# A change to a kernel

A Trainium2 kernel in raw Bass. Each change is traced through the code before it is run; then its result is given, and at the end why.

## The inputs

From the reference program:

~~~python
D_MODEL = 1024
BATCH = 1
SEQ = 256
DEPTH = 2
N_HEADS = 8
N_KV_HEADS = 2
HEAD_DIM = 64
ATTN_WIDTH = N_HEADS * HEAD_DIM
KV_WIDTH = N_KV_HEADS * HEAD_DIM
WINDOW = 128
BLOCK = 128
ROPE_DIM = HEAD_DIM // 4
ROPE_THETA = 500000.0
CONV_WIDTH = D_MODEL - ATTN_WIDTH
CONV_K = 3
MIX_WIDTH = ATTN_WIDTH + CONV_WIDTH
IN_WIDTH = ATTN_WIDTH + 2 * KV_WIDTH + 3 * CONV_WIDTH
SPLITS = (ATTN_WIDTH, ATTN_WIDTH + KV_WIDTH, ATTN_WIDTH + 2 * KV_WIDTH,
          ATTN_WIDTH + 2 * KV_WIDTH + CONV_WIDTH, ATTN_WIDTH + 2 * KV_WIDTH + 2 * CONV_WIDTH)
N_EXPERT_GROUPS = 4
EXPERTS_PER_GROUP = 8
N_EXPERTS = N_EXPERT_GROUPS * EXPERTS_PER_GROUP
TOP_K = 2
D_EXPERT = 512
MOE_BLOCK = 256
EPS = 1e-6
NEG_INF = -1e30
HEAD_DIM_2 = 128
ATTN_WIDTH_2 = N_HEADS * HEAD_DIM_2
IDX_HEADS = 16
IDX_DIM = 64
TOPK_MAX = 256
Q_BLOCK = 128
D_RNN = 1408
RNN_BLOCKS = 16
RNN_BLOCK_DIM = D_RNN // RNN_BLOCKS
CONV_WIDTH_2 = 4
LRU_C = 8.0
ROPE_THETA_2 = 10000.0
NORM_EPS = 1e-6
def setup_inputs(seed=0):
    out = dict(first_inputs(seed))
    for name, value in second_inputs(seed + 1).items():
        if name != "x":
            out[name + "_2"] = value
    return out
def setup_inputs(seed=0):
    import zlib
    import numpy as np
    out = dict(_drawn_inputs(seed))
    spreads = {}
    factors = {'attn_sink': 8.0,
     'norm_conv_out': 3.192,
     'b_router_group': 6.436,
     'b_router_expert': 4.127,
     'norm_g_2': 2.76,
     'conv_b_2': 3.291,
     'b_rg_2': 8.0,
     'b_ig_2': 8.0,
     'final_g_2': 2.78}
    for name, (base, spread) in spreads.items():
        noise = np.random.default_rng([zlib.crc32(name.encode()), seed]).standard_normal(out[name].shape)
        drawn = base * np.exp(spread * noise) if base else spread * noise
        out[name] = __import__('jax').numpy.asarray(drawn.astype(out[name].dtype))
    for name, factor in factors.items():
        out[name] = (out[name] * factor).astype(out[name].dtype)
    return out
~~~

## The kernel

This version passes the check below. Parts that the changes do not touch are left out, as marked.

~~~python
from contextlib import ExitStack
import numpy as np
import concourse.bass as bass
from concourse import mybir
F32 = mybir.dt.float32
F32R = mybir.dt.float32r
I32 = mybir.dt.int32
ALU = mybir.AluOpType
ACT = mybir.ActivationFunctionType
AX = mybir.AxisListType
P = 128
SEQ = 256
NT = SEQ // P
D = 1024
KD = D // P
# ... lines 16 to 24 left out
CW = D - QW
ROT1 = 8
GROUPS = 4
PER_GROUP = 8
NE = GROUPS * PER_GROUP
DE = 512
FE = DE // P
SLOTS = 64
ROUNDS = SEQ // SLOTS
ROUTER_W = GROUPS + NE
HD2 = 128
IH = 16
ID = 64
TOPK = min(256, SEQ // 4)
RNN = 1408
RT = RNN // P
# ... lines 41 to 49 left out
MB2 = MA2 + D
# ... lines 51 to 120 left out
class Steps:
# ... lines 122 to 134 left out
    def settle(self):
        if self.last is not None:
            self.eng.wait_ge(*self.last)
def program(nc, x_in, cols_in, rows_in, rope1_in, gains_in, router_in, w_in, w_out, w_gate, w_up, w_down,
            positions, w_in2, w_lru, w_oa, w_or, w_o, out):
    with ExitStack() as ctx:
        def sem(name):
            return ctx.enter_context(nc.semaphore(name))
        ring = ctx.enter_context(nc.sbuf_tensor("ring", [P, RING2, SLOT_F], F32))
        x = ctx.enter_context(nc.sbuf_tensor("x", [P, NT, D], F32))
        h = ctx.enter_context(nc.sbuf_tensor("h", [P, NT, D], F32))
# ... lines 146 to 150 left out
        zeros = ctx.enter_context(nc.sbuf_tensor("zeros", [P, P], F32))
        before = ctx.enter_context(nc.sbuf_tensor("before", [P, P], F32))
        iota_i = ctx.enter_context(nc.sbuf_tensor("iota_i", [P, SLOTS], I32))
        iota_f = ctx.enter_context(nc.sbuf_tensor("iota_f", [P, SLOTS], F32))
        cols = ctx.enter_context(nc.sbuf_tensor("cols", [P, DEPTH, NCOLS], F32))
        rows = ctx.enter_context(nc.sbuf_tensor("rows", [P, DEPTH * (ROUTER_W + HEADS) + INV2], F32))
        gain = ctx.enter_context(nc.sbuf_tensor("gain", [P, D], F32))
# ... lines 158 to 171 left out
        with nc.sbuf_tensor("work", [P, WORK], F32) as work:
            pass
        top = {}
        def carve(phase, *shape):
            n = int(np.prod(shape))
            at = top.get(phase, 0)
            top[phase] = at + n
            assert top[phase] <= WORK, (phase, top[phase])
            v = work[:, at:at + n]
            if len(shape) == 2:
                v = v.rearrange("p (a b) -> p a b", a=shape[0])
            if len(shape) == 3:
                v = v.rearrange("p (a b c) -> p a b c", a=shape[0], b=shape[1])
            return v
        window = carve("keep1", NT, SEQ)
        cos1 = carve("keep1", NROPE1)
        sin1 = carve("keep1", NROPE1)
        w_router = carve("keep1", KD, ROUTER_W)
        router_gain = carve("keep1", KD)
        top["mix1"] = top["moe"] = top["keep1"]
        qkv = carve("mix1", NT, QW + 2 * KVW)
        kswap = carve("mix1", NT, KVW)
        rt1 = carve("mix1", 4, NROPE1)
        qT1 = carve("mix1", HEADS // 2, SEQ)
        kT1 = carve("mix1", 2, SEQ)
        gb = carve("mix1", 4, SEQ)
        gc = carve("mix1", 4, SEQ)
        cu = carve("mix1", 4, SEQ + 2)
        yc = carve("mix1", 4, SEQ)
        yc_t = carve("mix1", SEQ)
        yT = carve("mix1", KD, SEQ)
        sq = carve("mix1", KD, SEQ)
# ... lines 204 to 209 stand in the diff
        hidT = carve("moe", FE * P)
# ... lines 211 to 216 stand in the diff
        y_hi, y_lo = y[:, 0], y[:, 1]
        extra = work[:, WORK - EXTRA * SLOT_F:].rearrange("p (a b) -> p a b", a=EXTRA)
        assert top["moe"] <= WORK - EXTRA * SLOT_F
        gain_second = work[:, 0:D]
        assert top["keep1"] >= D
        def gathered(half):
            return xg[:, half * KD // 2:(half + 1) * KD // 2].rearrange("p a b -> p (a b)")
        xr = carve("b2", RT, SEQ + TAPS2 - 1)
        top["b2"] += -top["b2"] % 8
        at_xc = top["b2"]
        xc = carve("b2", RT, SEQ)
        ra = carve("b2", RT, SEQ)
        at_ui = top["b2"]
        ui = carve("b2", RT, SEQ)
        qT = carve("b2", HEADS, SEQ)
        at_kT = top["b2"]
        kT = carve("b2", HEADS, SEQ)
        roped_at = top["b2"]
        roped = carve("b2", 4, 512)
        bias2 = carve("b2", 3 * P)
        iw = carve("b2", NT, IH)
        top["idx"] = roped_at
        relu = carve("idx", 2, 512)
        wk = carve("idx", 2, 3 * P)
        top["att"] = 0
        s2 = carve("att", 2, 3 * P)
        pT2 = carve("att", 2, 3 * P)
        assert top["att"] <= RT * (SEQ + 3)
# ... lines 245 to 252 left out
        def over_work(*parts):
            got, over = [], 0
            with ExitStack() as once:
                for name, at, *shape in parts:
                    if at > over:
                        once.enter_context(nc.sbuf_tensor(f"below_{name}", [P, at - over], F32))
                    got.append(once.enter_context(nc.sbuf_tensor(name, [P, *shape], F32R)))
                    over = at + int(np.prod(shape))
            return got
# ... lines 262 to 268 stand in the diff
        stream = ctx.enter_context(nc.sbuf_tensor("stream", [P, KD, 2, SEQ], F32R))
        hT_hi, hT_lo = stream[:, :, 0], stream[:, :, 1]
        w_hi = ctx.enter_context(nc.sbuf_tensor("w_hi", [P, CHUNKS, 512], F32R))
        w_lo = ctx.enter_context(nc.sbuf_tensor("w_lo", [P, CHUNKS, 512], F32R))
        banks = [ctx.enter_context(nc.psum_tensor(f"bank{b}", [P, 512], F32)) for b in range(BANKS)]
        psum_full = [sem(f"psum_full_{b}") for b in range(BANKS)]
        psum_read = [sem(f"psum_read_{b}") for b in range(BANKS)]
        x_loaded = [sem(f"x_loaded_{t}") for t in range(NT)]
        rope1_loaded = sem("rope1_loaded")
# ... lines 278 to 298 left out
        assign_ready = sem("assign_ready")
        trips_ready = sem("trips_ready")
        q_first_half = sem("q_first_half")
        angles_ready = sem("angles_ready")
        tables2_ready = sem("tables2_ready")
        lam_in = sem("lam_in")
        lam_exp = sem("lam_exp")
        decay_ready = sem("decay_ready")
        out_stored = sem("out_stored")
# ... lines 308 to 314 stand in the diff
        hT_lo_ready = sem("hT_lo_ready")
        chunk_hi = sem("chunk_hi")
        chunk_lo = sem("chunk_lo")
        chunk_used = sem("chunk_used")
        conv2_done = sem("conv2_done")
        tanh_ready = sem("tanh_ready")
        tanh_used = sem("tanh_used")
        root_ready = sem("root_ready")
        hidden_ready = sem("hidden_ready")
# ... lines 324 to 361 left out
        B2_PIECES = ([("in", Q2, 512), ("in", Q2 + 512, 512), ("in", K2, 512), ("in", K2 + 512, 512)]
# ... lines 363 to 368 left out
                     + [(kind, c0 + c, 256) for c in range(0, D, 256) for kind, c0 in (("in", MB2), ("or", 0))]
                     + [(kind, c0 + c, 256) for c in range(0, D, 256) for kind, c0 in (("in", MA2), ("oa", 0))]
# ... lines 371 to 409 left out
        MARKED0 = [sum(chunks_of(z) - (SPLIT[z][1] is not None) for z in range(q)) for q in range(len(SPLIT) + 1)]
        def chunk(layer, q, c):
            return layer * CHUNK0[-1] + CHUNK0[q] + c
        def chunk_left(eng, g):
# ... lines 414 to 416 left out
            if tile is not None and c == chunks_of(q) - 1:
# ... lines 418 to 436 left out
        def _(sp):
            for t in range(NT):
                sp.dma_start(x[:, t], x_in[t * P:(t + 1) * P]).then_inc(x_loaded[t], 16)
            for dst, src in ((rows[:], rows_in), (cols[:], cols_in), (pos_i[:], positions)):
                sp.dma_start(dst, src).then_inc(consts_loaded, 16)
            def left_by_experts(layer, slot):
                m = piece_last(TURN - MOE_RING + slot)
                sp.wait_ge(moe[layer][f"full{4 + m % 4}"], last_turn * PER_BANK + (m // 4 + 1))
# ... lines 445 to 457 left out
            def expert_piece(layer, e0, n):
                p, idx, slot = n // PER_PAIR, n % PER_PAIR, n % MOE_RING
                e = e0 + (2 * p + (idx % 2 if idx >= 4 else idx // 2))
                if idx >= 4:
                    src = w_down[layer].rearrange("e (p k) n -> e p k n", p=P)
                    dst = piece(slot, FE, D)
                else:
                    src = (w_gate if idx % 2 == 0 else w_up)[layer].rearrange("e (p k) n -> e p k n", p=P)
                    dst = piece(slot, KD, DE)
                sp.dma_start(dst, src[e]).then_inc(w_loaded[f"moe{layer}"][slot], 16)
            def experts(layer):
                for n in range(TURN):
# ... lines 470 to 474 left out
                    else:
                        m = piece_last(n - MOE_RING)
                        sp.wait_ge(moe[layer][f"full{4 + m % 4}"], m // 4 + 1)
                    expert_piece(layer, 0, n)
                sp.wait_ge(trips_ready, layer + 1)
                last = sp.value_load(trips_i[0:1, 1:2], min_val=GROUPS - 1, max_val=GROUPS * ROUNDS - 1)
                with sp.Fori(0, last) as i:
                    g = ((i + 1) % GROUPS) * PER_GROUP
                    for n in range(TURN):
                        m = piece_last((n - MOE_RING) % TURN)
                        sp.wait_ge(moe[layer][f"full{4 + m % 4}"],
# ... lines 486 to 492 left out
            for layer in range(DEPTH):
                for j, (kind, c0, n) in enumerate(B2_PIECES):
# ... lines 495 to 501 left out
                    if kind == "lru":
                        dst, src = ring[:, slot, 0:n], w_lru[layer, c0]
                    elif kind == "or":
                        dst = piece(slot, RT, n)
                        src = w_or[layer].rearrange("(k p) n -> p k n", p=P)[:, :, c0:c0 + n]
                    else:
                        w = {"in": w_in2, "oa": w_oa, "o": w_o}[kind]
                        dst = piece(slot, KD, n)
                        src = w[layer].rearrange("(k p) n -> p k n", p=P)[:, :, c0:c0 + n]
                    sp.dma_start(dst, src).then_inc(w_loaded["b2"][slot], 16)
# ... lines 512 to 516 left out
        def _(pool):
# ... lines 518 to 533 left out
            S(pool.iota(iota_i[:], [[1, SLOTS]], base=0, channel_multiplier=0))
# ... lines 535 to 541 left out
            def inverse_root(src, dst, n):
                pool.tensor_tensor(dst, src, power[:, 0:n], ALU.pow).then_inc(rstd_ready, 1)
# ... lines 544 to 547 left out
            for layer in range(DEPTH):
                inverse_rms(2 * layer)
                pool.wait_ge(router_loaded, 32 * (layer + 1))
                pool.tensor_tensor(w_router, w_router, router_gain.unsqueeze(2).to_broadcast([P, KD, ROUTER_W]), ALU.mult
# ... lines 552 to 574 left out
            for layer in range(DEPTH):
                inverse_rms(SECOND + layer)
                for q in range(QPAIR):
                    w = arrive2(pool, layer, SPLIT[q][0])
                    for k in range(KD):
# ... lines 580 to 582 left out
                        pool.tensor_tensor(w_lo[:, g % CHUNKS, 0:n], w[:, k], w_hi[:, g % CHUNKS, 0:n], ALU.subtract
# ... lines 584 to 586 left out
        def _(act):
# ... lines 588 to 594 left out
            def copy_hT(stage, *tiles):
                for j in tiles:
                    full(act, ("hT", stage, j))
                    act.copy(hT_part(j), bank(("hT", stage, j))[:].rearrange("p (a b) -> p a b", b=P)
                             ).then_inc(psum_read[TILE[("hT", stage, j)] % BANKS], 1)
            def empty(name, dst, src, func=ACT.Copy, **kw):
                full(act, name)
                act.activation(dst, src, func, **kw).then_inc(psum_read[TILE[name] % BANKS], 1)
# ... lines 603 to 612 left out
            for layer in range(DEPTH):
                if layer > 0:
                    for t in range(NT):
                        act.wait_ge(moe[layer - 1]["x_ready"], t + 1)
# ... lines 617 to 674 left out
                square(2 * layer + 1, 1)
                copy_hT(2 * layer + 1, 2)
                act.wait_ge(route_exp_in, 2 * layer + 1)
                act.activation(small[:, 3, :, 0:GROUPS], small[:, 2, :, 0:GROUPS], ACT.Exp).then_inc(route_exp_out, 1)
                act.wait_ge(route_exp_in, 2 * layer + 2)
                act.activation(stat[:, 40:42], stat[:, 38:40], ACT.Exp).then_inc(route_exp_out, 1)
                load_gain(2 * layer + 2)
                if layer == DEPTH - 1:
# ... lines 683 to 689 stand in the diff
                        act.wait_ge(M[f"read{4 + m % 4}"], i * PER_BANK + (m // 4 + 1))
                    def m_bank(m):
                        return banks[4 + m % 4]
                    for p in range(4):
                        m0 = PAIR_TILES * p
# ... lines 695 to 700 stand in the diff
                            m_full(m)
                            act.activation(hid[up, :].rearrange("s (f p) -> s f p", f=FE),
                                           m_bank(m)[gate, :].rearrange("s (p f) -> s f p", f=FE), ACT.Silu
                                           ).then_inc(M["silu"], 1)
                        m = m0 + T_HID
                        m_full(m)
                        act.copy(hidT, m_bank(m)[:]).then_inc(M[f"read{4 + m % 4}"], 1)
                        m_emptied(m0 + T_COMB)
                        for hf in range(2):
                            m = m0 + T_OUT + hf
# ... lines 711 to 721 stand in the diff
            for layer in range(DEPTH):
                stage = SECOND + layer
                for t in range(NT):
                    if layer == 0:
                        act.wait_ge(h_ready, NT * BETWEEN + t + 1)
                    else:
                        emptied(act, ("out2", layer - 1, 2 + t))
                    square(stage, t)
                    copy_hT(stage, *((0, 1) if t == 0 else (2,)))
# ... lines 731 to 733 left out
                act.copy(hT_hi, hT[:]).then_inc(hT_hi_ready, 1)
                def round_weights(q, k0, k1):
                    w = arrive2(act, layer, SPLIT[q][0])
                    for k in range(k0, k1):
# ... lines 738 to 740 left out
                        act.copy(w_hi[:, g % CHUNKS, 0:w.shape[2]], w[:, k]).then_inc(chunk_hi, 1)
                def empty_ropeT(c):
                    name = ("ropeT", layer, c)
                    if c < 12:
                        dst = (qT, kT, iqT)[c // 4]
                        pc, t = (c % 4) // 2, c % 2
                        empty(name, dst[:, 4 * pc:4 * pc + 4, t * P:(t + 1) * P],
# ... lines 748 to 764 left out
                for q in (QXR, QXR + 1, QXR + 2):
                    round_weights(q + 1, 0, CHUNKS)
                    for j in range(4 * (q - QXR), min(4 * (q - QXR) + 4, RT)):
                        full(act, ("xr", layer, j))
                        act.copy(xr[:, j, TAPS2 - 1:], bank(("xr", layer, j))[:, 0:SEQ]).then_inc(xr_half, 1)
# ... lines 770 to 820 left out
                def round_words(q, c0=0, c1=None):
                    words = arrived_words(act, layer, SPLIT[q][0])
                    for c in range(c0, chunks_of(q) if c1 is None else c1):
# ... lines 824 to 826 left out
                        act.copy(w_hi[:, g % CHUNKS, 0:src.shape[1]], src).then_inc(chunk_hi, 1)
                def round_merged(k):
                    act.wait_ge(merged_ready, KD * layer + k + 1)
                    act.copy(act_hi[:, k], merged[:, k]).then_inc(merged_hi, 1)
                round_words(QPAIR)
                emptied(act, ("gr", layer, 5))
                act.copy(act_hi[:], ui[:, 0:KD]).then_inc(ui_hi_ready, 1)
                act.copy(ui_hi_rest[:], ui[:, KD:]).then_inc(ui_hi_ready, 1)
                round_words(QPAIR + 1)
                emptied(act, ("ga", layer, HEADS - 1))
                for half in range(2):
                    g = ga_all[:, 4 * half:4 * half + 4]
                    S(act.activation(g, g, ACT.Silu), silu_ga)
                for pair in range(PAIRS):
# ... lines 841 to 848 left out
                    if pair == 0:
                        for half in range(2):
                            act.wait_ge(attn_gated, 2 * layer + half + 1)
                            act.copy(gated[:, 0, 4 * half:4 * half + 4], qT[:, 4 * half:4 * half + 4]).then_inc(gated_hi, 1)
# ... lines 853 to 864 left out
        def _(dve):
            S = Steps(dve, own_dve)
            def mean_square(stage, t):
                dve.wait_ge(sumsq_ready, NT * stage + t + 1)
                dve.tensor_scalar(stat[:, 2 + t:3 + t], stat[:, t:t + 1], 1.0 / D, EPS, ALU.mult, ALU.add
# ... lines 870 to 872 left out
            def scale_rows(stage, t, dst=h, k0=0, k1=KD):
# ... lines 874 to 878 left out
                into, of, by = dst[:, t], x[:, t], gain_second if stage == SECOND else gain[:]
# ... lines 880 to 884 left out
            def normalise(stage, t, dst=h):
                mean_square(stage, t)
                root_known(stage, t)
                scale_rows(stage, t, dst)
# ... lines 889 to 897 left out
            def second_block_tables():
# ... lines 899 to 910 left out
                S(dve.tensor_scalar(cos2[:], cos2[:], ROUNDER, None, ALU.subtract))
                for part in TWO_PI_PARTS:
                    S.settle()
                    S(dve.scalar_tensor_tensor(out=ang[:], in0=cos2[:], scalar=-part, in1=ang[:],
# ... lines 915 to 943 left out
            def first_mixer(layer):
# ... lines 945 to 963 left out
                for t in range(NT):
                    a, b = heads[t][:, :, 0:ROT1], heads[t][:, :, ROT1:2 * ROT1]
                    S(dve.tensor_tensor(a, tmp[0][t], tmp[1][t], ALU.subtract))
# ... lines 967 to 1018 left out
                for i in range(8):
                    hf, t, part = OUT1[i]
# ... lines 1021 to 1024 left out
                    S.marks(dve.scalar_tensor_tensor(out=xs, in0=bank(name)[:], scalar=stat[:, 12 + 2 * part + t:13 + 2 * part + t],
# ... lines 1026 to 1030 left out
            def pick_first(dst, src, mx, idx, wide, far):
                n = src.shape[-1]
                S(dve.tensor_tensor(dst, src, mx.unsqueeze(2).to_broadcast([P, NT, n]), ALU.is_equal))
                S.settle()
                S(dve.scalar_tensor_tensor(out=wide, in0=dst, scalar=-far, in1=idx, op0=ALU.mult, op1=ALU.add))
# ... lines 1036 to 1038 left out
                S(dve.tensor_tensor(dst, wide, stat[:, 42:44].unsqueeze(2).to_broadcast([P, NT, n]), ALU.is_equal))
                S.settle()
            def router(layer):
# ... lines 1042 to 1050 left out
                for t in range(NT):
                    rstd = stat[:, 4 + t:5 + t]
                    S(dve.scalar_tensor_tensor(out=small[:, 0, t, 0:GROUPS], in0=lg[:, t, 0:GROUPS], scalar=rstd,
                                               in1=bias[:, 0:GROUPS], op0=ALU.mult, op1=ALU.add))
                for t in range(NT):
                    rstd = stat[:, 4 + t:5 + t]
                    ins = dve.scalar_tensor_tensor(out=small[:, 1, t], in0=lg[:, t, GROUPS:ROUTER_W], scalar=rstd,
                                                   in1=bias[:, GROUPS:], op0=ALU.mult, op1=ALU.add)
# ... lines 1059 to 1062 left out
                gl = small[:, 0, :, 0:GROUPS]
# ... lines 1064 to 1066 left out
                S(dve.tensor_tensor(small[:, 2, :, 0:GROUPS], gl, gmax.unsqueeze(2).to_broadcast([P, NT, GROUPS]),
                                    ALU.subtract), route_exp_in)
                oh = small[:, 4, :, 0:GROUPS]
                idx_g = idx[:, 0:GROUPS].unsqueeze(1).to_broadcast([P, NT, GROUPS])
                pick_first(oh, gl, gmax, idx_g, small[:, 5, :, 0:GROUPS], 64.0)
                S(dve.tensor_scalar(oh, oh, -NEG, NEG, ALU.mult, ALU.add))
                S.settle()
                for t in range(NT):
                    S(dve.tensor_tensor(small[:, 6, t].rearrange("p (g e) -> p g e", g=GROUPS),
                                        small[:, 1, t].rearrange("p (g e) -> p g e", g=GROUPS),
                                        small[:, 4, t, 0:GROUPS].unsqueeze(2).to_broadcast([P, GROUPS, PER_GROUP]), ALU.add))
                S.settle()
                idx_e = idx.unsqueeze(1).to_broadcast([P, NT, NE])
# ... lines 1080 to 1090 left out
                S(dve.tensor_tensor(stat[:, 38:40], m2, m1, ALU.subtract), route_exp_in)
# ... lines 1092 to 1100 left out
            def gates(layer):
                dve.wait_ge(route_exp_out, 2 * layer + 2)
                S(dve.tensor_reduce(stat[:, 44:46], small[:, 3, :, 0:GROUPS], AX.X, ALU.add))
# ... lines 1104 to 1117 left out
            def turns(layer):
                S.settle()
                for r in range(1, ROUNDS):
                    S(dve.tensor_scalar(stat[:, 50 + r:51 + r], stat[:, 50:51], float(SLOTS * r), float(GROUPS),
                                        ALU.is_gt, ALU.mult))
                S.settle()
                S(dve.tensor_reduce(stat[:, 54:55], stat[:, 51:50 + ROUNDS], AX.X, ALU.add))
                S.settle()
                S(dve.tensor_scalar(trips_i[:, 1:2], stat[:, 54:55], float(GROUPS - 1), None, ALU.add))
                S(dve.tensor_scalar(trips_i[:, 0:1], stat[:, 54:55], float(GROUPS), None, ALU.add), trips_ready)
                S.settle()
            def experts(layer):
                M = moe[layer]
# ... lines 1131 to 1137 stand in the diff
                    T.settle()
                    T(dve.tensor_scalar(slots, slots, -float(SLOTS), None, ALU.add))
                def gates_of_pair(T, b, e0):
                    T(dve.tensor_copy(pair_gates[:, b], small[:, 12, :, bass.ds(e0, 2)]), M["gated"])
                picks(S, 0, 0)
                gates(layer)
                S.settle()
# ... lines 1145 to 1151 stand in the diff
                        dve.wait_ge(M[f"full{4 + m % 4}"], i * PER_BANK + (m // 4 + 1))
                    def m_bank(m):
                        return banks[4 + m % 4]
                    for p in range(4):
                        m0 = PAIR_TILES * p
# ... lines 1157 to 1162 stand in the diff
                            dve.wait_ge(M["silu"], i * 8 + (2 * p + side + 1))
                            act_h = hid[up, :].rearrange("s (f p) -> s f p", f=FE)
                            dve.tensor_tensor(act_h, act_h, m_bank(m)[up, :].rearrange("s (p f) -> s f p", f=FE), ALU.mult
                                              ).then_inc(M[f"read{4 + m % 4}"], 1)
                        e_next = cur + 2 * (p + 1) if p < 3 else nxt
                        picks(T, (p + 1) % 2, e_next)
                        gates_of_pair(T, (p + 1) % 2, e_next)
                        m = m0 + T_COMB
                        m_full(m)
                        dve.tensor_copy(comb[:, p % 2], m_bank(m)[:, 0:SEQ])
                        dve.tensor_copy(slot_gate[0:64], m_bank(m)[0:64, SEQ:SEQ + 1])
                        T.marks(dve.tensor_copy(slot_gate[64:P], m_bank(m)[64:P, SEQ + 1:SEQ + 2]),
                                M[f"read{4 + m % 4}"], i * PER_BANK + (m // 4 + 1))
                        for hf in range(2):
                            m = m0 + T_OUT + hf
                            cs = slice(hf * 512, (hf + 1) * 512)
                            dve.wait_ge(M["y_hi"], i * 8 + (2 * p + hf + 1))
                            T.settle()
# ... lines 1181 to 1190 stand in the diff
                        xs = x[:, t, hf * 512:(hf + 1) * 512]
                        S(dve.tensor_tensor(xs, banks[2 * t + hf][:], xs, ALU.add), M["x_ready"] if hf else None)
                for t in range(NT):
                    normalise(2 * layer + 2, t, h if layer + 1 < DEPTH else x)
            def second(layer):
                stage = SECOND + layer
                if layer == 0:
                    dve.wait_ge(tables2_ready, 1)
                    S.settle()
# ... lines 1200 to 1202 left out
                dve.tensor_tensor(hT_lo, hT[:], hT_hi, ALU.subtract).then_inc(hT_lo_ready, 1)
                for c in range(14):
# ... lines 1205 to 1209 left out
                    half = HD2 // 2 if c < 8 else ID // 2
                    t0 = 0 if c < 8 else HD2 // 2
                    nh = 512 // (2 * half) if c < 12 else 1
                    src = bank(name)[:, 0:nh * 2 * half].rearrange("p (h s d) -> p h s d", h=nh, s=2)
                    dst = roped[:, c % 4, 0:nh * 2 * half].rearrange("p (h s d) -> p h s d", h=nh, s=2)
                    tmp = ropetmp[:, c % 2, 0:nh * 2 * half].rearrange("p (h s d) -> p h s d", h=nh, s=2)
                    cs = cos2[:, t, t0:t0 + half].unsqueeze(1).to_broadcast([P, nh, half])
                    sn = sin2[:, t, t0:t0 + half].unsqueeze(1).to_broadcast([P, nh, half])
                    for s in range(2):
                        S(dve.tensor_tensor(dst[:, :, s], src[:, :, s], cs, ALU.mult))
# ... lines 1220 to 1223 left out
                    S.marks(dve.tensor_tensor(dst[:, :, 0], dst[:, :, 0], tmp[:, :, 0], ALU.subtract),
                            psum_read[TILE[name] % BANKS], uses(name))
                    S(dve.tensor_tensor(dst[:, :, 1], dst[:, :, 1], tmp[:, :, 1], ALU.add), roped2 if c < 12 else None)
# ... lines 1227 to 1276 left out
                S(dve.tensor_scalar(wk[:, 1], wk[:, 0], TAKEN, -NEG, ALU.is_equal, ALU.mult))
# ... lines 1278 to 1333 left out
                def rest_of_words(q, c0=0, c1=None):
                    words = arrived_words(dve, layer, SPLIT[q][0])
                    for c in range(c0, chunks_of(q) if c1 is None else c1):
# ... lines 1337 to 1340 left out
                        dve.tensor_tensor(w_lo[:, g % CHUNKS, 0:n], src, w_hi[:, g % CHUNKS, 0:n], ALU.subtract
                                          ).then_inc(chunk_lo, 1)
                def rest_of_merged(k):
                    dve.wait_ge(merged_hi, KD * layer + k + 1)
                    dve.tensor_tensor(merged_lo_t[:, k], merged[:, k], act_hi[:, k], ALU.subtract).then_inc(merged_lo, 1)
# ... lines 1346 to 1354 left out
                for part, (ks, hi) in enumerate(((slice(0, KD), act_hi[:]), (slice(KD, RT), ui_hi_rest[:]))):
                    dve.wait_ge(ui_hi_ready, 2 * layer + part + 1)
                    dve.tensor_tensor(ui_lo[:, ks], ui[:, ks], hi, ALU.subtract).then_inc(ui_lo_ready, 1)
                rest_of_words(QPAIR + 1)
                S.settle()
                for half in range(2):
                    dve.wait_ge(silu_ga, 2 * layer + half + 1)
                    y = qT[:, 4 * half:4 * half + 4]
                    S(dve.tensor_tensor(y, y, ga_all[:, 4 * half:4 * half + 4], ALU.mult), attn_gated)
                sig = [s2.rearrange("p a b -> p (a b)")[:, b * SEQ:(b + 1) * SEQ] for b in range(2)]
                for pair in range(PAIRS):
# ... lines 1366 to 1379 left out
                    if pair == 0:
                        for half in range(2):
                            hs = slice(4 * half, 4 * half + 4)
                            dve.wait_ge(gated_hi, 2 * layer + half + 1)
                            dve.tensor_tensor(gated[:, 1, hs], qT[:, hs], gated[:, 0, hs], ALU.subtract).then_inc(gated_lo, 1)
# ... lines 1385 to 1401 left out
            S(dve.tensor_scalar(slot_number, iota_f[:], 1.0, None, ALU.add))
# ... lines 1403 to 1416 left out
        def _(pe):
# ... lines 1418 to 1440 left out
                    emptied(pe, ("hT", stage, j))
            def by_token(name, w, n, t):
                claim(name)
                for k in range(KD):
                    mm = pe.matmul(bank(name)[:, 0:n], hT[:, k, t * P:(t + 1) * P], w[:, k, 0:n],
                                   start=(k == 0), stop=(k == KD - 1))
                done(mm, name)
            def by_feature(dst, w, f, rhs=None, nk=KD):
                rhs = hT if rhs is None else rhs
# ... lines 1450 to 1461 stand in the diff
                seg = f"mix{layer}"
                def arrive(j):
                    pe.wait_ge(w_loaded[seg][mixer_piece(j)], mixer_count(j))
                    return piece(mixer_piece(j), KD, MIX_PIECES[j][2])
                if layer > 0:
                    for t in range(NT):
                        turn_h(2 * layer, t, IDLE_EXPERTS if t == 0 else 0)
                        pe.wait_ge(q_first_half, 32)
# ... lines 1470 to 1510 left out
                def scores(hh):
# ... lines 1512 to 1514 left out
                    kk = kT1[r, 0 if hh % 2 == hh // 4 else 1]
                    for qb in range(NT):
                        mm = pe.matmul(bank(name)[:, qb * SEQ:(qb + 1) * SEQ], qT1[r, hh // 2, qb * P:(qb + 1) * P], kk,
                                       start=True, stop=True)
                    done(mm, name)
                def mixer_out(i):
                    hf, t, part = OUT1[i]
# ... lines 1522 to 1524 left out
                    for j in range(4):
                        mm = pe.matmul(bank(name)[:], yT[:, 4 * part + j, t * P:(t + 1) * P], w_[:, 4 * part + j],
# ... lines 1527 to 1562 left out
                for part in range(2):
                    for t in range(NT):
                        o = (2 * part + t) * P
                        for j in range(4):
                            mm = pe.matmul(bank(name)[:, o:o + P], sq[:, 4 * part + j, t * P:(t + 1) * P], ones[:],
# ... lines 1568 to 1607 left out
                M = moe[layer]
                seg = f"moe{layer}"
# ... lines 1610 to 1619 left out
                def turn(i, first):
                    def m_claim(m):
                        if m >= MOE_BANKS or not first:
                            pe.wait_ge(M[f"read{4 + m % 4}"], i * PER_BANK + m // 4)
                    def m_emptied(m):
                        pe.wait_ge(M[f"read{4 + m % 4}"], i * PER_BANK + (m // 4 + 1))
                    def m_bank(m):
                        return banks[4 + m % 4]
                    def m_done(mm, m):
                        mm.then_inc(M[f"full{4 + m % 4}"], 1)
                    def weights_in(p, idx):
                        n = PER_PAIR * p + idx
                        pe.wait_ge(w_loaded[seg][n % MOE_RING], (i * ROUND_TRIPS + (n // MOE_RING + 1)) * 16)
                        return piece(n % MOE_RING, *((KD, DE) if idx < 4 else (FE, D)))
                    def scatter(p):
# ... lines 1635 to 1637 left out
                        for t in range(NT):
                            for hf in range(2):
                                for part in (y_hi, y_lo):
                                    mm = pe.matmul(banks[2 * t + hf][:], comb[:, p % 2, t * P:(t + 1) * P],
                                                   part[:, hf * 512:(hf + 1) * 512],
                                                   start=(first and p == 0 and part is y_hi), stop=True,
                                                   skip_group_check=True)
                        return mm
                    for p in range(4):
# ... lines 1647 to 1656 stand in the diff
                            wg, wu = weights_in(p, 2 * side), weights_in(p, 2 * side + 1)
                            m_claim(m)
                            for k in range(KD):
                                if side == 0 and k % (KD // 2) == 0:
                                    m_emptied(m0 + T_XG + k // (KD // 2))
                                lhs = xg[:, k, side * SLOTS:(side + 1) * SLOTS]
                                pe.matmul(m_bank(m)[gate, :], lhs, wg[:, k], start=(k == 0), stop=(k == KD - 1),
                                          skip_group_check=True)
                                mu = pe.matmul(m_bank(m)[up, :], lhs, wu[:, k], start=(k == 0), stop=(k == KD - 1),
                                               skip_group_check=True)
                            m_done(mu, m)
                        if p > 0 or not first:
# ... lines 1669 to 1673 left out
                        for f in range(FE):
                            mm = pe.transpose(m_bank(m)[:, f * P:(f + 1) * P], hid[:, f * P:(f + 1) * P], ident[:])
                        m_done(mm, m)
                        m = m0 + T_COMB
                        m_claim(m)
                        pe.wait_ge(M["gated"], i * 4 + (p + 1))
                        for t in range(NT):
                            pe.transpose(m_bank(m)[:, t * P:(t + 1) * P], pick[:, b, t], ident[:])
                        for t in range(NT):
                            mm = pe.matmul(m_bank(m)[:, SEQ:SEQ + 2], pick[:, b, t], pair_gates[:, b, t],
                                           start=(t == 0), stop=(t == NT - 1))
                        m_done(mm, m)
# ... lines 1686 to 1689 left out
                        for hf in range(2):
                            for f in range(FE):
                                for side in range(2):
                                    r = slice(64 * side, 64 * side + 64)
                                    mm = pe.matmul(m_bank(m0 + T_OUT + hf)[r, :],
# ... lines 1695 to 1697 left out
                                    if f == FE - 1 and side == 1:
                                        m_done(mm, m0 + T_OUT + hf)
                turn(0, True)
                pe.wait_ge(trips_ready, layer + 1)
                more = pe.value_load(trips_i[0:1, 1:2], min_val=GROUPS - 1, max_val=GROUPS * ROUNDS - 1)
                with pe.Fori(0, more) as j:
                    turn(j + 1, False)
                for b in range(MOE_BANKS, BANKS):
                    pe.wait_ge(M[f"read{b}"], (more + 1) * PER_BANK)
                for t in range(NT):
                    for hf in range(2):
                        for part in (y_hi, y_lo):
                            mm = pe.matmul(banks[2 * t + hf][:], comb[:, 1, t * P:(t + 1) * P],
                                           part[:, hf * 512:(hf + 1) * 512], start=False, stop=True,
                                           skip_group_check=True)
                mm.then_inc(M["scattered"], 1)
            for layer in range(DEPTH):
# ... lines 1715 to 1747 left out
                def split_pair(pair, hi, lo, val_ready):
# ... lines 1749 to 1752 left out
                    for part in range(2):
                        q = QPAIR + 2 * pair + part
                        x_hi, x_lo = (hT_hi, hT_lo) if part == 0 else (hi, lo)
                        if part == 1:
                            pe.wait_ge(*val_ready)
                        nk = SPLIT[q][2] // 256
                        for c in range(chunks_of(q)):
                            g = chunk(layer, q, c)
                            pe.wait_ge(chunk_lo, g + 1)
                            for k in range(2 * c, min(2 * c + 2, nk)):
                                for f in range(2):
                                    dst = bank(names[f])[:, part * SEQ:(part + 1) * SEQ]
# ... lines 1765 to 1767 left out
                                    pe.matmul(dst, w_hi[:, g % CHUNKS, fs], hi_k, start=(k == 0), **kw)
                                    pe.matmul(dst, w_hi[:, g % CHUNKS, fs], lo_k, start=False, **kw)
                                    mm = pe.matmul(dst, w_lo[:, g % CHUNKS, fs], hi_k, start=False, **kw)
                                    if part == 1 and k == nk - 1:
                                        done(mm, names[f])
                            if part == 0 or c < chunks_of(q) - 1:
                                mm.then_inc(chunk_used, 1)
                def split_product(q, ready=None, x_hi=hT_hi, x_lo=hT_lo):
# ... lines 1776 to 1779 left out
                    for k in range(KD):
                        g = chunk(layer, q, k)
                        pe.wait_ge(chunk_lo, g + 1)
                        if ready is not None:
                            pe.wait_ge(ready, KD * layer + k + 1)
                        for t in range(NT):
                            dst, ts = bank(names[t])[:], slice(t * P, (t + 1) * P)
                            pe.matmul(dst, x_hi[:, k, ts], w_hi[:, g % CHUNKS], start=(k == 0), stop=False)
                            pe.matmul(dst, x_lo[:, k, ts], w_hi[:, g % CHUNKS], start=False, stop=False)
                            mm = pe.matmul(dst, x_hi[:, k, ts], w_lo[:, g % CHUNKS], start=False, stop=(k == KD - 1))
# ... lines 1790 to 1888 left out
def _columns(v):
    return v.reshape(-1, P).T
def _block_diagonal(w):
    whole = np.zeros((RNN, RNN), w.dtype)
    for b in range(RB):
        whole[b * RBD:(b + 1) * RBD, b * RBD:(b + 1) * RBD] = w[b]
    return np.concatenate([whole[i * P:(i + 1) * P, j * P:(j + 1) * P] for j, i in BLOCK_PAIRS], axis=1)
def kernel(**inputs):
# ... lines 1897 to 1916 left out
    gains = np.broadcast_to(gains[:, None], (gains.shape[0], P, D))
    router = np.concatenate([a["w_router_group"], a["w_router_expert"]], axis=2)
    lru = np.stack([np.stack([_block_diagonal(a[n][l]) for n in ("w_rg_2", "w_ig_2")]) for l in range(DEPTH)])
    arrays = {
        "x_in": a["x"].reshape(SEQ, D), "cols_in": cols, "rows_in": rows, "rope1_in": rope1, "gains_in": gains,
        "router_in": router, "w_in": a["w_in"], "w_out": a["w_out"], "w_gate": a["w_expert_gate"],
        "w_up": a["w_expert_up"], "w_down": a["w_expert_down"], "positions": a["positions_2"].reshape(NT, P).T,
# ... lines 1924 to 1929 left out
    out = nc.dram_tensor("out_dram", (SEQ, D), F32, kind="ExternalOutput").ap()
    program(nc, *args.values(), out)
    r = run_bass_kernel_spmd(nc, [{f"{k}_dram": v for k, v in arrays.items()}], core_ids=[0])
    return r.results[0]["out_dram"].reshape(1, SEQ, D)
~~~

## The check

Each version is built for the chip and then run in the instruction-level simulator with its race detector on. The run must end, and the outputs must be finite and agree with the reference within bounds. A version can fail by a data race, a semaphore race, a deadlock, NaN or inf, wrong values, a read of memory that it has not written, or a refusal by the build. The simulator fills memory that was never written with NaN and refuses most reads of bytes that still belong to an earlier tile.

## Change 1, to the kernel above

~~~diff
--- before.py
+++ after.py
@@ -204,6 +204,8 @@
         s1 = carve("mix1", 2, NT, SEQ)
         pT1 = carve("mix1", 2, NT, SEQ)
         xg = carve("moe", KD, 2 * SLOTS)
+        top["moe"] += -top["moe"] % 8
+        at_pick = top["moe"]
         pick = carve("moe", 2, NT, 2 * SLOTS)
         pair_gates = carve("moe", 2, NT, 2)
         hid = carve("moe", DE)
@@ -211,6 +213,8 @@
         top["moe"] += -top["moe"] % 8
         at_comb = top["moe"]
         carve("moe", 2, SEQ)
+        at_parts = top["moe"]
+        carve("moe", 2, NT, D)
         slot_gate = stat[:, 56:57]
         slot_number = small[:, 13].rearrange("p a b -> p (a b)")
         y = act_hi[:].rearrange("p a b -> p (a b)").rearrange("p (a b) -> p a b", a=2)
@@ -262,7 +266,9 @@
         ui_hi_rest, merged_lo_t, ui_lo, gated = over_work(("ui_hi_rest", 6 * SEQ, RT - KD, SEQ),
                                                           ("merged_lo_t", at_xc, KD, SEQ), ("ui_lo", at_ui, RT, SEQ),
                                                           ("gated", at_kT, 2, HEADS, SEQ))
-        comb, = over_work(("comb", at_comb, 2, SEQ))
+        pick_r, comb, h_parts = over_work(("pick_r", at_pick, 2, NT, 2 * SLOTS), ("comb", at_comb, 2, SEQ),
+                                          ("h_parts", at_parts, 2, NT, D))
+        h_hi, h_lo = h_parts[:, 0], h_parts[:, 1]
         ctx.enter_context(nc.sbuf_tensor("under_work", [P, WORK], F32))
         with nc.sbuf_tensor("ring_tail", [P, RING - RING2, SLOT_F], F32) as ring_tail:
             pass
@@ -308,7 +314,7 @@
         SEGS = ["mix0", "moe0", "mix1", "moe1", "b2"]
         w_loaded = {s: [sem(f"w_loaded_{s}_{k}") for k in range(RING + EXTRA)] for s in SEGS}
         moe = [{n: sem(f"moe{l}_{n}") for n in ["picked", "gated", "full4", "full5", "full6", "full7", "read4", "read5", "read6",
-                                                "read7", "silu", "y_hi", "scattered", "dve", "x_ready"]}
+                                                "read7", "silu", "y_hi", "scattered", "dve", "x_ready", "h_hi", "h_lo"]}
                for l in range(DEPTH)]
         roped2 = sem("roped2")
         hT_hi_ready = sem("hT_hi_ready")
@@ -683,7 +689,7 @@
                     full(act, ("rank", layer, 0))
                     act.dma_start(gain_second, gains_in[SECOND]).then_inc(gain_second_loaded, 16)
                 M = moe[layer]
-                def turn(i):
+                def turn(i, first):
                     def m_full(m):
                         act.wait_ge(M[f"full{4 + m % 4}"], i * PER_BANK + (m // 4 + 1))
                     def m_emptied(m):
@@ -695,6 +701,9 @@
                         m = m0 + T_XG
                         m_full(m)
                         act.copy(gathered(0), m_bank(m)[:]).then_inc(M[f"read{4 + m % 4}"], 1)
+                        if first and p == 0:
+                            for t in range(NT):
+                                act.copy(h_hi[:, t], h[:, t]).then_inc(M["h_hi"], 1)
                         for side in range(2):
                             m = m0 + T_GU + side
                             up, gate = (slice(0, 64), slice(64, P)) if side == 0 else (slice(64, P), slice(0, 64))
@@ -711,11 +720,11 @@
                             m_full(m)
                             act.activation(y_hi[:, hf * 512:(hf + 1) * 512], m_bank(m)[:], ACT.Copy, scale=slot_gate
                                            ).then_inc(M["y_hi"], 1)
-                turn(0)
+                turn(0, True)
                 act.wait_ge(trips_ready, layer + 1)
                 more = act.value_load(trips_i[0:1, 1:2], min_val=GROUPS - 1, max_val=GROUPS * ROUNDS - 1)
                 with act.Fori(0, more) as j:
-                    turn(j + 1)
+                    turn(j + 1, False)
             for t in range(NT):
                 act.wait_ge(moe[DEPTH - 1]["x_ready"], t + 1)
                 square(BETWEEN, t)
@@ -1131,7 +1140,7 @@
                 def picks(T, b, e0):
                     slots = small[:, 14, :, bass.ds(e0, 2)]
                     for t in range(NT):
-                        T(dve.tensor_tensor(pick[:, b, t].rearrange("p (a b) -> p a b", a=2),
+                        T(dve.tensor_tensor(pick_r[:, b, t].rearrange("p (a b) -> p a b", a=2),
                                             slot_number.unsqueeze(1).to_broadcast([P, 2, SLOTS]),
                                             slots[:, t].unsqueeze(2).to_broadcast([P, 2, SLOTS]), ALU.is_equal),
                           M["picked"] if t == NT - 1 else None)
@@ -1145,7 +1154,7 @@
                 gates_of_pair(S, 0, 0)
                 turns(layer)
                 STEPS = 2 * 4
-                def turn(i, cur, nxt):
+                def turn(i, cur, nxt, first):
                     T = Steps(dve, M["dve"], {M["dve"].name: i * STEPS, M["picked"].name: i * 4 + 1,
                                               M["gated"].name: i * 4 + 1})
                     def m_full(m):
@@ -1157,6 +1166,10 @@
                         m = m0 + T_XG + 1
                         m_full(m)
                         dve.tensor_copy(gathered(1), m_bank(m)[:]).then_inc(M[f"read{4 + m % 4}"], 1)
+                        if first and p == 0:
+                            for t in range(NT):
+                                dve.wait_ge(M["h_hi"], t + 1)
+                                dve.tensor_tensor(h_lo[:, t], h[:, t], h_hi[:, t], ALU.subtract).then_inc(M["h_lo"], 1)
                         for side in range(2):
                             m = m0 + T_GU + side
                             up = slice(0, 64) if side == 0 else slice(64, P)
@@ -1181,10 +1194,10 @@
                             dve.scalar_tensor_tensor(out=y_lo[:, cs], in0=m_bank(m)[:], scalar=slot_gate, in1=y_hi[:, cs],
                                                      op0=ALU.mult, op1=ALU.subtract).then_inc(M[f"read{4 + m % 4}"], 1)
                     assert T.n[M["dve"].name] == STEPS
-                turn(0, 0, PER_GROUP)
+                turn(0, 0, PER_GROUP, True)
                 more = dve.value_load(trips_i[0:1, 1:2], min_val=GROUPS - 1, max_val=GROUPS * ROUNDS - 1)
                 with dve.Fori(0, more) as j:
-                    turn(j + 1, ((j + 1) % GROUPS) * PER_GROUP, ((j + 2) % GROUPS) * PER_GROUP)
+                    turn(j + 1, ((j + 1) % GROUPS) * PER_GROUP, ((j + 2) % GROUPS) * PER_GROUP, False)
                 dve.wait_ge(M["scattered"], 1)
                 for t in range(NT):
                     for hf in range(2):
@@ -1450,12 +1463,13 @@
                 for k in range(nk):
                     mm = pe.matmul(dst, w[:, k, f * P:(f + 1) * P], rhs[:, k], start=(k == 0), stop=(k == nk - 1))
                 return mm
-            def gather(dst, half, b):
+            def gather(dst, half, b, parts, wanted):
                 for kk in range(KD // 2):
                     k = half * KD // 2 + kk
                     for t in range(NT):
-                        mm = pe.matmul(dst[:, kk * P:(kk + 1) * P], h[:, t, k * P:(k + 1) * P], pick[:, b, t],
-                                       start=(t == 0), stop=(t == NT - 1))
+                        for part in parts:
+                            mm = pe.matmul(dst[:, kk * P:(kk + 1) * P], part[:, t, k * P:(k + 1) * P], wanted[:, b, t],
+                                           start=(t == 0 and part is parts[0]), stop=(t == NT - 1 and part is parts[-1]))
                 return mm
             pe.wait_ge(masks_ready, 1)
             for layer in range(DEPTH):
@@ -1647,10 +1661,13 @@
                         b = p % 2
                         m0 = PAIR_TILES * p
                         pe.wait_ge(M["picked"], i * 4 + (p + 1))
+                        whole = first and p == 0
+                        if first and p == 1:
+                            pe.wait_ge(M["h_lo"], NT)
                         for half in range(2):
                             m = m0 + T_XG + half
                             m_claim(m)
-                            m_done(gather(m_bank(m), half, b), m)
+                            m_done(gather(m_bank(m), half, b, (h,) if whole else (h_hi, h_lo), pick if whole else pick_r), m)
                         for side in range(2):
                             m = m0 + T_GU + side
                             up, gate = (slice(0, 64), slice(64, P)) if side == 0 else (slice(64, P), slice(0, 64))
~~~

### Trace

1. The hunks in order.
   - Carve: `top["moe"]` is rounded to 8 before `pick`, and `at_pick` is kept. After `comb`, `at_parts` and `carve("moe", 2, NT, D)` add 4096 floats.
   - `over_work`: F32R tensors `pick_r` and `h_parts` join `comb`; `h_hi` and `h_lo` are its halves.
   - Semaphores: `h_hi` and `h_lo` per layer, four more in all.
   - ACT: `turn(i, first)`; in turn 0, pair 0, it copies `h` to `h_hi`, two increments.
   - DVE: `picks` writes `pick_r`; in turn 0, pair 0, it subtracts into `h_lo`, two increments.
   - PE: `gather` loops over parts. Turn 0, pair 0 uses `h` with `pick`; all other gathers use `h_hi, h_lo` with `pick_r`, after a wait `h_lo >= NT`.

2. Placement. `over_work` pads by `at - over`, so parts must come in rising order: `at_pick < at_comb < at_parts`. `comb` is 2·256 = 512 floats and `at_parts = at_comb + 512`, so `h_parts` needs no padding and starts exactly there. `pick_r` is 2·2·128 = 512 floats, the same as `pick`, with the same `[2, NT, 128]` order. `pick_r[:, b, t]` and `pick[:, b, t]` therefore name the same bytes.

3. Does the larger moe area fit? `assert top["moe"] <= WORK - EXTRA * SLOT_F` guards it and keeps `h_parts` out of the expert weight slots at the tail. The constants `WORK`, `EXTRA` and `SLOT_F` are left out, so no total can be formed. The b2 carve alone is 2849 + 3·2816 plus `qT`, `kT` and `roped` of 2048 each, `bias2` of 384 and `iw` of 32, near 17,900 floats. The moe side is about 7,200 above keep1. SBUF itself does not grow, because all of it lies under `under_work`. An open point, but nothing printed shows an overflow.

4. Are the new operands legal? `act.copy(h_hi[:, t], h[:, t])` rounds F32 to F32R, the form of `act.copy(hT_hi, hT[:])`. The DVE subtract has the form of `dve.tensor_tensor(hT_lo, hT[:], hT_hi, ALU.subtract)`. Each matmul has one dtype on both sides: `h` with `pick` F32, or the parts with `pick_r` F32R. Stationary is [128,128], moving is [128,128], output is 128 fp32 columns of one bank. All operands start at partition 0.

5. Who writes the bytes that PE reads as `pick`? DVE writes them through `pick_r`, with `M["picked"]` on t = 1. Values are 0.0 or 1.0, exact under any rounding. The word is 4 bytes either way, so `pe.transpose(..., pick[:, b, t], ident[:])`, the gate matmul and the first gather read correct F32 values. PE waits `i * 4 + (p + 1)`: 1 for the first pair, 2 for the second.

6. Overwriting a pick buffer: at pair p DVE writes buffer (p+1)%2, last used by pair p−1. At p = 1 it writes buffer 0. Its earlier `m_full(m0 + T_COMB)` for pair 0 covers the comb transposes and gate matmuls, and the gathers stand before those on PE. The Trainium skill's TensorE page says matmuls start and complete in program order, so the older gathers are complete too.

7. Accumulation flags. For kk = 0 the four matmuls are t0/hi with start, t0/lo, t1/hi, t1/lo with stop. Then kk = 1 starts afresh on columns 128..255. The PSUM page says a first matmul clears the bits of the whole bank but not its data. Group kk = 0 has already finished, so its data stay. With `(h,)`, part 0 is also the last, giving start at t = 0 and stop at t = 1 as before. No partial sum is cut.

8. Is all of `h` known when ACT copies it? ACT waits `full4 >= 1` for half 0, whose matmuls read only columns 0..511, yet it copies 1024 columns. Could the second half still be in DVE's hands? On PE, the first turn's half 1 follows half 0 with only `m_claim`, which waits nothing for early tiles in turn 0. Hence any wait that makes the half-1 reads safe stood before half 0 as well, and ACT inherits it through the full4 increment. That ordering covers both tiles.

9. DVE: `m_full(1)`, copy, then `h_hi >= 1`, subtract t = 0, `h_hi >= 2`, subtract t = 1. Both increments come from ACT in order, so 1 means tile 0. The increments sit on the compute instructions, so they mean completion. These subtracts bypass `T`, so `T.n == STEPS` is unaffected. Nothing later on DVE reads `h_lo`.

10. PE in turn 0, p = 1: `h_lo >= 2`. This implies both DVE subtracts are complete, and each waited for its ACT copy, so `h_hi` is covered as well. Turns i ≥ 1 issue no wait, but the same queue has already passed it. A middle trip, i = 2, p = 0, has `first` False, uses the parts and finds them unchanged.

11. Can the new waits lock? After pair 0's XG tiles are full, ACT copies without further waits. DVE needs only full5 and those copies. PE continues pair 0's gate/up work without needing `h_lo`, because `m_emptied` is incremented by the copies that precede the new work. No wait leads back to PE's p = 1 gate: the chain ends.

12. Later writers. `normalise(2 * layer + 2, t, h)` rewrites `h` after `scattered` and after DVE's own `h_hi` waits, so ACT's reads are ordered. Layer 1's mixer reuses `work` after `x_ready`, which follows `scattered`, hence after the last gather. Layer 1 has its own semaphores, so the counts start at zero.

13. What did the new region hold? `h_parts` starts about 3,080 floats above keep1 and lies over mix1's `qT1` to `yc`. Its producers and readers feed `yT` and the output matmuls that PE ran before the gather, so ACT's write follows them. One question remains: `cu` has two padding columns per feature. `cu` starts 5,376 floats plus `rt1` above keep1, inside the new region. If those columns are zeroed only once, layer 1 would read stale `h` parts there. The lines that zero them are left out. What must persist is carved under `keep1`, and `cu` is not, which points to a rewrite per layer without proving it.

14. Accuracy: `h_hi + h_lo` recovers nearly all of fp32, and the selector is exactly 0 or 1, so the gathered value errs far below the check's bounds.

15. Weighing. No printed line gives a race, lock or wrong read. The riskiest new access is PE's read of `h_hi`/`h_lo` at p = 1, closed by `pe.wait_ge(M["h_lo"], NT)`. The residual risks are the `cu` padding and the unseen space constants. The forecast is that the version passes.

Verdict before the run: it passes the check (chance of passing: 79 in 100).

### Result

The version read memory that it had not written, or went out of bounds.

~~~text
RuntimeError: Attempt to read data for sbuf tensor work (id: 33) accessed memory that's potentially conflicting with
  - pick_r (line 263, 
~~~

## Trying a fix

The message, cut after `line 263,`, refuses a read through `work` of bytes that belong to `pick_r`. Step 5 took the shared word as enough. Change 1 makes `picks` write `pick_r[:, b, t]`, laid at `at_pick`, but PE still reads `pick`, a view of `work`, in turn 0's pair-0 gather, the transposes and the gate matmul. The repair can supply an F32 selector written through `work` and an F32R selector elsewhere, because those readers pair it with F32 `h`, `ident` and `pair_gates`. `w_hi[:, 0]` has exactly 2·2·128 = 512 F32R words, and its printed uses are in the second block. `h_parts` likewise lies over `cu`, which the old moe area did not reach. If the left-out lines zero its padding once, which is likely enough, layer 1 reads it through `work` too. `stream` has exactly 4096 words.

~~~diff
--- before.py
+++ after.py
@@ -205,6 +205,4 @@
         pT1 = carve("mix1", 2, NT, SEQ)
         xg = carve("moe", KD, 2 * SLOTS)
-        top["moe"] += -top["moe"] % 8
-        at_pick = top["moe"]
         pick = carve("moe", 2, NT, 2 * SLOTS)
         pair_gates = carve("moe", 2, NT, 2)
@@ -214,6 +212,4 @@
         at_comb = top["moe"]
         carve("moe", 2, SEQ)
-        at_parts = top["moe"]
-        carve("moe", 2, NT, D)
         slot_gate = stat[:, 56:57]
         slot_number = small[:, 13].rearrange("p a b -> p (a b)")
@@ -267,7 +263,5 @@
                                                           ("merged_lo_t", at_xc, KD, SEQ), ("ui_lo", at_ui, RT, SEQ),
                                                           ("gated", at_kT, 2, HEADS, SEQ))
-        pick_r, comb, h_parts = over_work(("pick_r", at_pick, 2, NT, 2 * SLOTS), ("comb", at_comb, 2, SEQ),
-                                          ("h_parts", at_parts, 2, NT, D))
-        h_hi, h_lo = h_parts[:, 0], h_parts[:, 1]
+        comb, = over_work(("comb", at_comb, 2, SEQ))
         ctx.enter_context(nc.sbuf_tensor("under_work", [P, WORK], F32))
         with nc.sbuf_tensor("ring_tail", [P, RING - RING2, SLOT_F], F32) as ring_tail:
@@ -277,4 +271,7 @@
         w_hi = ctx.enter_context(nc.sbuf_tensor("w_hi", [P, CHUNKS, 512], F32R))
         w_lo = ctx.enter_context(nc.sbuf_tensor("w_lo", [P, CHUNKS, 512], F32R))
+        pick_r = w_hi[:, 0].rearrange("p (a b c) -> p a b c", a=2, b=NT)
+        h_parts = stream[:].rearrange("p a b c -> p (a b c)").rearrange("p (a b c) -> p a b c", a=2, b=NT)
+        h_hi, h_lo = h_parts[:, 0], h_parts[:, 1]
         banks = [ctx.enter_context(nc.psum_tensor(f"bank{b}", [P, 512], F32)) for b in range(BANKS)]
         psum_full = [sem(f"psum_full_{b}") for b in range(BANKS)]
@@ -1141,5 +1138,8 @@
                     slots = small[:, 14, :, bass.ds(e0, 2)]
                     for t in range(NT):
-                        T(dve.tensor_tensor(pick_r[:, b, t].rearrange("p (a b) -> p a b", a=2),
+                        dve.tensor_tensor(pick_r[:, b, t].rearrange("p (a b) -> p a b", a=2),
+                                          slot_number.unsqueeze(1).to_broadcast([P, 2, SLOTS]),
+                                          slots[:, t].unsqueeze(2).to_broadcast([P, 2, SLOTS]), ALU.is_equal)
+                        T(dve.tensor_tensor(pick[:, b, t].rearrange("p (a b) -> p a b", a=2),
                                             slot_number.unsqueeze(1).to_broadcast([P, 2, SLOTS]),
                                             slots[:, t].unsqueeze(2).to_broadcast([P, 2, SLOTS]), ALU.is_equal),
~~~

Each selector is now written and read through one tensor. The added compare stands before the counted one on the same queue, so `picked` covers both and `STEPS` stays 8. No space is added. The second block rewrites `w_hi` and `stream` only after `x_ready`, which follows `scattered` and every gather. The remaining risk is a left-out first-block use of `w_hi` or `stream`, or a race rule on the uncounted compare; `comb` offers a precedent for the latter. Chance of passing: 80 in 100.

The patched version failed with a data race.

~~~text
RaceCondition: Single-core race (core 0)
WRITE(w_hi) without proper synchronization with prior op WRITE(ring_tail) that updates w_loaded_moe0_5 to 16, but this WRITE only waited on w_loaded_moe0_5 >= 0. The prior op is SDMA packets on HWDGE queue of SP (qSPDynamicHW) engines 0,1,2,3,4,5,6,7,8,9,10,11,12,13,14,15 (#18 on engine 0).
Prior Instruction I-77 :  SP DMACopy wait:S[psum_full_3]>=7 out=[dt.float32@ring_tail_set+4096:[[8192, 128], [1, 4096]]] in=[dt.float32@w_down_dram_set+524288:[[4096, 128], [1, 4096]]] queue=qSPDynamicHW mode=Copy oob_is_err=True cce_op=AluOpType.bypass single_packet=False ant_dge_precooked=True  update:S[w_loaded_moe0_5]+=16
[cut]
~~~

### A second try, on top of the first

The read through `work` is not what is reported now; the first patch chose bad storage. The message, cut after its first prior operation, says that a write of `w_hi` is not ordered after SP's write of `ring_tail`, a `w_down` piece at +4096, counted on `w_loaded_moe0_5`. `ring_tail` is opened and closed just before `stream`, `w_hi` and `w_lo`, so these take its bytes, and in the expert phase those bytes are weight slots. `picks` writes `pick_r` there without waiting. The parts in `stream` would collide likewise. Both need words that are free in this phase: own carves in `work` behind `comb`, `pick_r` with 512 and `h_parts` with 4096, and `pick` kept separate. `h_parts` then again lies over `cu`; DVE zeroes its first two columns before each later mixer.

~~~diff
--- before.py
+++ after.py
@@ -212,4 +212,8 @@
         at_comb = top["moe"]
         carve("moe", 2, SEQ)
+        at_pick = top["moe"]
+        carve("moe", 2, NT * 2 * SLOTS)
+        at_parts = top["moe"]
+        carve("moe", 2, NT, D)
         slot_gate = stat[:, 56:57]
         slot_number = small[:, 13].rearrange("p a b -> p (a b)")
@@ -263,5 +267,7 @@
                                                           ("merged_lo_t", at_xc, KD, SEQ), ("ui_lo", at_ui, RT, SEQ),
                                                           ("gated", at_kT, 2, HEADS, SEQ))
-        comb, = over_work(("comb", at_comb, 2, SEQ))
+        comb, pick_r, h_parts = over_work(("comb", at_comb, 2, SEQ), ("pick_r", at_pick, 2, NT, 2 * SLOTS),
+                                          ("h_parts", at_parts, 2, NT, D))
+        h_hi, h_lo = h_parts[:, 0], h_parts[:, 1]
         ctx.enter_context(nc.sbuf_tensor("under_work", [P, WORK], F32))
         with nc.sbuf_tensor("ring_tail", [P, RING - RING2, SLOT_F], F32) as ring_tail:
@@ -271,7 +277,4 @@
         w_hi = ctx.enter_context(nc.sbuf_tensor("w_hi", [P, CHUNKS, 512], F32R))
         w_lo = ctx.enter_context(nc.sbuf_tensor("w_lo", [P, CHUNKS, 512], F32R))
-        pick_r = w_hi[:, 0].rearrange("p (a b c) -> p a b c", a=2, b=NT)
-        h_parts = stream[:].rearrange("p a b c -> p (a b c)").rearrange("p (a b c) -> p a b c", a=2, b=NT)
-        h_hi, h_lo = h_parts[:, 0], h_parts[:, 1]
         banks = [ctx.enter_context(nc.psum_tensor(f"bank{b}", [P, 512], F32)) for b in range(BANKS)]
         psum_full = [sem(f"psum_full_{b}") for b in range(BANKS)]
@@ -949,4 +952,6 @@
                 S(dve.tensor_scalar(decay[:], lam_t[:, 3], LRU_C / 2, None, ALU.mult), decay_ready)
             def first_mixer(layer):
+                if layer > 0:
+                    S(dve.memset(cu[:, :, 0:2], 0.0))
                 stage = 2 * layer
                 last_hT(stage)
~~~

`pick`, `comb`, `pick_r` and `h_parts` are now disjoint and none lies in a weight slot, provided the `top["moe"]` assertion has room for 512 more floats; its constants are left out. DVE zeroes `cu`'s first columns after its wait on `scattered`, hence after the last gather. The risks are that space total, another engine zeroing the same columns in each layer, and first-mixer accesses that assumed a free region. Chance of passing: 70 in 100.

The patched version passed the check.

The patched version passed in the simulator, not on a chip. The run confirms separate bytes for `pick` and `pick_r`, and room for 512 more floats. It costs those floats and a second compare per tile in `picks`. Turn 0's first pair could skip it, since its gather takes `pick if whole else pick_r`. The `cu` hunk guesses at left-out lines.

## Why change 1 failed

The rule that decides the case is the check's own: it "refuses most reads of bytes that still belong to an earlier tile". Ownership follows the tensor that the bytes were written through, even where address, order and value agree. Before the change, `picks` wrote `pick` itself, so writer and readers shared one name.

The first patch broke a second rule: a tensor opened and closed early leaves its bytes to the tensors allocated next, so their writers must wait for those bytes' other users.

By the code a chip would likely be unharmed by the version with change 1 (not run): the addresses match, `picked` orders write before read, and the values are exactly 0.0 or 1.0. That objection is the checker's.

The trace in hindsight. Step 5 went wrong. It closed on word size and exact values, assuming that matching bytes suffice. Step 2 had already found that both names "name the same bytes", which is the conflict itself.

The printed code showed the contrast. `comb` is carved without a name, by a bare `carve("moe", 2, SEQ)`; in the printed lines it is written and read only as `comb`. `h_parts` follows the same pattern. `pick` alone kept a live `work` view with readers while its writer moved to another tensor.

Step 15's "No printed line gives a race, lock or wrong read" is therefore false under this check, and it ranked the wrong access as riskiest; the `h_hi`/`h_lo` read did not need mending. As to the `cu` question of step 13, the patched version zeroes two columns for layer 1.

The first try looked for left-out uses of `w_hi` and `stream`. The printed `with nc.sbuf_tensor("ring_tail", [P, RING - RING2, SLOT_F], F32) as ring_tail:` with its `pass`, just before them, already showed that the bytes were shared.

To carry over. When a change moves a write to an overlay tensor of another dtype on the same SBUF bytes, list every remaining reader of the old view. This simulator refuses most reads through the old tensor even where address, order and value all agree, until the bytes are written through the old tensor again. Before borrowing an idle tensor instead, check what else is laid over its bytes.
